# A change to a kernel

A Trainium2 kernel in raw Bass. Each change is traced through the code before it is run; then its result is given, and at the end why.

## The inputs

From the reference program:

~~~python
D_MODEL = 1024
BATCH = 1
SEQ = 512
DEPTH = 1
DEC_BATCH = 8
DEC_SEQ = 8
PAST_LEN = 2048
PAGE_SIZE = 128
HEAD_DIM = 64
MIX_WIDTH = D_MODEL
A_WIDTH = MIX_WIDTH // 2
B_WIDTH = MIX_WIDTH - A_WIDTH
A_HEADS = A_WIDTH // HEAD_DIM
B_HEADS = B_WIDTH // (2 * HEAD_DIM)
B_VDIM = 2 * HEAD_DIM
DILATIONS = ((128, 1), (512, 4), (2048, 16))
WINDOW_MAX = 2048
BAND_BLOCK = 128
D_FF = ((8 * D_MODEL // 3 + 127) // 128) * 128
ROPE_THETA = 10000.0
LN_EPS = 1e-5
RMS_EPS = 1e-5
DEEPNORM_ALPHA = (2.0 * DEPTH) ** 0.25
DEEPNORM_BETA = (8.0 * DEPTH) ** -0.25
FFN_RES = 0.5
N_ADA = 9
QKV_SPLITS = (A_WIDTH, 2 * A_WIDTH, 3 * A_WIDTH,
              3 * A_WIDTH + 2 * B_HEADS * HEAD_DIM,
              3 * A_WIDTH + 4 * B_HEADS * HEAD_DIM)
QKV_WIDTH = 3 * A_WIDTH + 4 * B_HEADS * HEAD_DIM + B_HEADS * B_VDIM
kernel_name = "hybrid_dilated_diff_attn_decoder_step"
_drawn_inputs = setup_inputs
def setup_inputs(seed: int = 0) -> dict:
    key = jax.random.key(seed)
    ks = jax.random.split(key, 24)
    f32 = jnp.float32
    n_pages = PAST_LEN // PAGE_SIZE
    n_pool = (DEC_BATCH * n_pages * 5) // 4
    w_buf = min(WINDOW_MAX, PAST_LEN)
    def nrm(k, shape, scale=1.0):
        return jax.random.normal(k, shape, f32) * scale
    perm = jax.random.permutation(ks[8], n_pool)
    page_table = perm[: DEC_BATCH * n_pages].reshape(DEC_BATCH, n_pages).astype(jnp.int32)
    return {
        "x_prompt": nrm(ks[0], (BATCH, SEQ, D_MODEL)),
        "x_sample": nrm(ks[1], (DEC_BATCH, DEC_SEQ, D_MODEL)),
        "c_prompt": nrm(ks[2], (BATCH, D_MODEL)),
        "c_sample": nrm(ks[3], (DEC_BATCH, D_MODEL)),
        "cache_win_k": nrm(ks[4], (DEPTH, DEC_BATCH, w_buf, A_HEADS, HEAD_DIM)),
        "cache_win_v": nrm(ks[5], (DEPTH, DEC_BATCH, w_buf, A_HEADS, HEAD_DIM)),
        "cache_diff_k": nrm(ks[6], (DEPTH, n_pool, PAGE_SIZE, B_HEADS, 2, HEAD_DIM)),
        "cache_diff_v": nrm(ks[7], (DEPTH, n_pool, PAGE_SIZE, B_HEADS, B_VDIM)),
        "page_table": page_table,
        "ln_g": 1.0 + nrm(ks[9], (DEPTH, 3, D_MODEL), 0.02),
        "ln_b": nrm(ks[10], (DEPTH, 3, D_MODEL), 0.02),
        "w_ada": nrm(ks[11], (DEPTH, D_MODEL, N_ADA * D_MODEL), D_MODEL ** -0.5),
        "b_ada": nrm(ks[12], (DEPTH, N_ADA * D_MODEL), 0.02),
        "ffn1_w_in": nrm(ks[13], (DEPTH, D_MODEL, 2 * D_FF), D_MODEL ** -0.5),
        "ffn1_w_out": nrm(ks[14], (DEPTH, D_FF, D_MODEL), DEEPNORM_BETA * D_FF ** -0.5),
        "ffn2_w_in": nrm(ks[15], (DEPTH, D_MODEL, 2 * D_FF), D_MODEL ** -0.5),
        "ffn2_w_out": nrm(ks[16], (DEPTH, D_FF, D_MODEL), DEEPNORM_BETA * D_FF ** -0.5),
        "w_qkv": nrm(ks[17], (DEPTH, D_MODEL, QKV_WIDTH), D_MODEL ** -0.5),
        "w_o": nrm(ks[18], (DEPTH, MIX_WIDTH, D_MODEL), DEEPNORM_BETA * MIX_WIDTH ** -0.5),
        "diff_lambda": nrm(ks[19], (DEPTH, 4, HEAD_DIM), 0.1),
        "subln_g": 1.0 + nrm(ks[20], (DEPTH, B_VDIM), 0.02),
    }
def setup_inputs(seed=0):
    import zlib
    import numpy as np
    out = dict(_drawn_inputs(seed))
    spreads = {}
    factors = {'diff_lambda': 3.619, 'subln_g': 29.619, 'cache_win_k': 3.828, 'cache_win_v': 3.541}
    for name, (base, spread) in spreads.items():
        noise = np.random.default_rng([zlib.crc32(name.encode()), seed]).standard_normal(out[name].shape)
        drawn = base * np.exp(spread * noise) if base else spread * noise
        out[name] = __import__('jax').numpy.asarray(drawn.astype(out[name].dtype))
    for name, factor in factors.items():
        out[name] = (out[name] * factor).astype(out[name].dtype)
    return out
~~~

## The kernel

This version passes the check below. Parts that the changes do not touch are left out, as marked.

~~~python
import math
from contextlib import ExitStack
import concourse.bass as bass
import numpy as np
from concourse import mybir
F32 = mybir.dt.float32
F32R = mybir.dt.float32r
I32 = mybir.dt.int32
ALU = mybir.AluOpType
ACT = mybir.ActivationFunctionType
AX_X = mybir.AxisListType.X
ds = bass.ds
P = 128
D = 1024
DB = D // P
NPR = 512
PT_ = NPR // P
NB = 8
NS = 8
NSM = NB * NS
T = NPR + NSM
TH = T // 2
# ... lines 23 to 26 left out
NC_ = 1 + NB
# ... lines 28 to 30 left out
QW = 512
E = 64
PAST = 2048
PAGE = 128
NPAGE = PAST // PAGE
# ... lines 36 to 40 left out
MASKED = -1e30
# ... lines 42 to 44 left out
FAR_J = 8
FAR_G = P // FAR_J
A_FAR = (PAST - DENSE) // 16 // FAR_G
A_TILES = A_FAR + A_NEAR
A_KEYS = A_TILES * P
A_CHUNKS = (3, 3, 2, 2)
B_CHUNKS = (4, 4, 4, 4)
KV_TILES = A_TILES + NPAGE
RING = KV_TILES // 2
NEWW = 2 * NSM - NS
# ... lines 55 to 76 left out
    new = np.full((P, 2, NEWW), MASKED, np.float32)
    own = query - np.arange(NS)[None, :]
# ... lines 79 to 84 left out
def build(nc, x_prompt, x_sample, c_prompt, c_sample, win_k, win_v, diff_k, diff_v, page_table, ln_g, ln_b,
# ... lines 86 to 88 left out
    with ExitStack() as ctx:
        sems = {}
        def sem(name):
            if name not in sems:
                sems[name] = ctx.enter_context(nc.semaphore(name))
            return sems[name]
# ... lines 95 to 102 left out
        ident, _ = place("ident", [P, P])
        one_d, _ = place("one_d", [P, P])
        one_v, _ = place("one_v", [P, P])
        modT, _ = place("modT", [P, NM, DB, NC_])
        colT, _ = place("colT", [P, 128])
        stat, _ = place("stat", [P, 64])
# ... lines 109 to 120 left out
        tmp, _ = place("tmp", [P, 4, T])
        hreg = at[0]
        hhi, _ = place("hhi", [P, DB, T], F32R)
        hlo, hend = place("hlo", [P, DB, T], F32R)
# ... lines 125 to 143 left out
        QT, o = place("QT", [P, 8, T], offset=freg)
# ... lines 145 to 149 left out
        PTd, o3 = place("PTd", [P, NPAGE + 1, P], offset=PTo)
        S0, o3 = place("S0", [P, A_KEYS + NSM], offset=o3)
        assert o3 <= o
        k_ring, o4 = place("k_ring", [P, RING, QW], offset=o)
# ... lines 154 to 157 left out
        v_ring, o = place("v_ring", [P, RING, QW], offset=hreg)
        KC, o = place("KC", [P, 4, QW], offset=o)
        QB, o = place("QB", [P, 2, 4, 32], offset=o)
        On, o = place("On", [P, P], offset=o)
        part, o = place("part", [P, 4, NS], offset=o)
# ... lines 163 to 165 left out
        S = (S0, S1)
# ... lines 167 to 206 left out
        ps = ctx.enter_context(nc.psum_tensor("ps", [P, 8, 512], F32))
        block = ctx.enter_context(nc.Block())
        def pairs(eng, n, body, tail=0, head=1):
# ... lines 210 to 216 left out
        STANDARD = 9
# ... lines 218 to 224 left out
        wo = Weights("w_o", DB, DB * P, qkv)
# ... lines 226 to 232 left out
        def split_hi(ph, c, slot):
            n = c // 2 * 16 if isinstance(c, int) else (c - slot) * 8
            nc.scalar.wait_ge(ph.landed[slot], 8 * ph.base + n + 16)
            if not (isinstance(c, int) and c < 2):
                nc.scalar.wait_ge(ph.used, ph.base + c - 1)
            elif ph.before:
                nc.scalar.wait_ge(ph.before.used, ph.before.base + ph.before.chunks)
            w = ph.width
            nc.scalar.activation(whi[:, slot, 0:w], w32[:, slot, 0:w], ACT.Copy).then_inc(ph.hi, 1)
        def split_lo(ph, c, slot):
            nc.vector.wait_ge(ph.hi, ph.base + c + 1)
            w = ph.width
            nc.vector.tensor_tensor(wlo[:, slot, 0:w], w32[:, slot, 0:w], whi[:, slot, 0:w].bitcast(F32),
                                    ALU.subtract).then_inc(ph.lo, 1)
# ... lines 247 to 324 left out
            def lower(d):
                eng.wait_ge(sem("step_rest"), st * DB + d + 1)
                eng.activation(hlo[:, d, 0:NPR], tmp[:, d % 2, 0:NPR], ACT.Identity, bias=modT[:, 3 * st, d, 0:1],
                               scale=1.0).then_inc(sem("step_hlo"), 1)
# ... lines 329 to 374 left out
            def lower(i):
                eng.wait_ge(sem("t_hi"), 4 * f + i)
                eng.tensor_tensor(sumlo[:, i - 1], t(i), sumhi[:, i - 1].bitcast(F32), ALU.subtract).then_inc(sem("t_lo"), 1)
# ... lines 378 to 475 left out
                eng.wait_ge(sem("cols"), 2)
# ... lines 477 to 646 left out
        def project_scalar(st, ph, i_ln, after):
# ... lines 648 to 681 left out
            eng.activation(tmp[:, 0, 2 * TQ:3 * TQ], tmp[:, 0, TQ:2 * TQ], ACT.Sqrt, bias=stat[:, 5:6],
                           scale=1.0).then_inc(sem("step_std"), 1)
# ... lines 684 to 727 left out
        def standard_scalar(j):
            eng = nc.scalar
            last = j == STANDARD - 1
# ... lines 731 to 748 left out
        def standard_vector(j):
            eng = nc.vector
            last = j == STANDARD - 1
# ... lines 752 to 801 left out
        def landed_by(g, i):
            part_ = loads_of(g)[i]
# ... lines 804 to 816 left out
        def ring_loads(f, w_in, w_out):
# ... lines 818 to 821 left out
            for g, (ffn, kind, n) in enumerate(GROUPS):
# ... lines 823 to 828 left out
                for i in (A11, S2, S3) if kind == "out" else (A11, S1, A12, A22):
# ... lines 830 to 835 left out
                    if kind == "out":
                        half, d = divmod(n, DB)
                        k0 = half * HB + 4 * i
                        src = wo_[:, k0:k0 + blocks_of(g, i), d * P:(d + 1) * P]
                    else:
                        k0, c0 = (4 if i in (A12, A22) else 0), (FF if i in (S1, A22) else 0) + n * P
                        src = wi[:, k0:k0 + 4, c0:c0 + P]
                    dst = ring_raw[g % 2][i][:, 0:blocks_of(g, i), :]
                    eng.dma_start(dst, src).then_inc(landed_sem(g, i), 16)
        def ring_sums(g):
# ... lines 846 to 848 left out
            def free(i):
# ... lines 850 to 925 left out
        def second_unit_tensor():
            pe = nc.tensor
            g = group_of(1, "in", 1)
            for i in operands(g):
                pe.wait_ge(sem("g_lo"), count_before(g, i) + 1)
                k0, bank = (4 if i in (A12, A22) else 0), standard_banks(1, 1) + (2 if i in (S1, A22) else 0)
                for k in range(4):
                    for h in range(2):
                        cols = slice(h * TH, (h + 1) * TH)
# ... lines 935 to 940 left out
        def unit_tensor(f, u):
# ... lines 942 to 949 left out
            bank = {A11: a, S2: b, S3: c, S1: b, A12: a, S4: b, A22: c}
# ... lines 951 to 975 left out
        def out_blocks(g, banks, hooks):
            pe = nc.tensor
            for i in operands(g):
                pe.wait_ge(sem("g_lo"), count_before(g, i) + 1)
                for k in range(blocks_of(g, i)):
# ... lines 981 to 983 left out
                    for h in range(2):
                        cols = slice(h * TH, (h + 1) * TH)
# ... lines 986 to 1247 left out
        def ada_vector(i):
            eng = nc.vector
            eng.wait_ge(sem("mod_turned"), i + 1)
            src = ps[:, 6 + i % 2, 0:256].rearrange("p (h j c) -> p j h c", h=2, j=4)[:, :, :, 0:NC_]
            dst = modT[:, i, :, :].rearrange("p (j h) c -> p j h c", h=2)
# ... lines 1253 to 1305 left out
            pe.wait_ge(sem("cols"), 1)
# ... lines 1307 to 1335 left out
            eng.tensor_copy(colT[:, 0:121], ps[:, 7, 0:121]).then_inc(sem("cols"), 1)
            eng.wait_ge(sem("cols"), 1)
            eng.wait_ge(sem("rows_turned"), 3)
            eng.tensor_copy(xT[:, :, NPR:T], ps[:, 3, :].rearrange("p (k s) -> p k s", s=NSM)).then_inc(sem("cols"), 1)
# ... lines 1340 to 1347 left out
            eng.wait_ge(sem("cols"), 2)
        ROTS = (0, 1, 3, 4)
        VS = (2, 5)
# ... lines 1351 to 1365 left out
        def qkv_sync(load):
# ... lines 1367 to 1374 left out
            def store(g):
                op, os_ = (flat(a) for a in outs[g])
                for t in range(PT_ + 1):
# ... lines 1378 to 1382 left out
                    src = rot[0:n, t, :] if g in ROTS else V[0:n, VS.index(g), t, :]
                    dst = op[t * P:(t + 1) * P, :] if t < PT_ else os_
# ... lines 1385 to 1473 left out
        def qkv_tensor():
# ... lines 1475 to 1477 left out
            for g in range(6):
                for c in range(4):
                    if 4 * g + c >= BY_SLICE:
# ... lines 1481 to 1484 left out
                        for t in range(PT_ + 1):
                            if c == 0 and 5 * g + t >= 6:
                                g0, t0 = divmod(5 * g + t - 6, 5)
# ... lines 1488 to 1508 left out
        def qkv_scalar():
            eng = nc.scalar
            def copy_turned(g, t):
# ... lines 1512 to 1514 left out
                dst = (QT if g in (0, 3) else KT)[:, 4 * (g // 3):4 * (g // 3) + 4, t * P:t * P + n]
                src = ps[:, 6 + r % 2, :].rearrange("p (f t) -> p f t", f=4)[:, :, 0:n]
# ... lines 1517 to 1536 left out
        def qkv_vector():
# ... lines 1538 to 1547 left out
            def rotate(g, t):
# ... lines 1549 to 1556 left out
                src = (both if t == PT_ else ps[:, qkv_bank(g, t), :]).rearrange("p (h e) -> p h e", e=E // 2)
# ... lines 1558 to 1585 left out
        QUARTERS = 8
        LAG = 5
        DRAIN = 6
        HEADS = 4 * 2 + 4
        CH = (A_CHUNKS, B_CHUNKS)
# ... lines 1591 to 1596 left out
        def landed_at(b, m, c):
            return 16 * (b * (DMAS[0][c] + DMAS[1][c]) + DMAS[0][c] + m * DMAS[1][c])
        def first_tile(i):
            return sum(CH[k // 4][k % 4] for k in range(i))
        def ring_tile(i, k):
            return (first_tile(i) + k) % RING
        def freed_quarters(b, i):
# ... lines 1604 to 1607 left out
            return QUARTERS * run + max(k for k in range(QUARTERS) if first_tile(k) <= tile) + 1
        def positive(n):
            return not isinstance(n, int) or n > 0
        def back(b, i, lag):
            return (b, i - lag) if i >= lag else (b - 1, i - lag + QUARTERS)
        def alive(b):
            return not isinstance(b, int) or 0 <= b < NB
        def mixer_of(b, run):
            return run if not isinstance(b, int) else int(b >= 4)
        def over_sequences(eng, body):
            body(0, 0)
            with eng.Fori(1, 4) as b:
                body(b, 0)
# ... lines 1621 to 1627 stand in the diff
        def quarters(b):
            return range(QUARTERS if alive(b) else DRAIN)
        def step_of(pm, i):
            return divmod(i, 4) if pm == 0 else (i % 2, i // 2)
        def turn_of(pm, b, i):
            return QUARTERS * b + i if pm == 0 else 16 + 4 * b + i // 2
# ... lines 1634 to 1637 left out
        def ends_head(pm, i):
            return i % 4 == 3 if pm == 0 else i == 7
        def turned(pm, i):
            return PTp1 if pm == 0 and i >= 4 else PTp0
        def head_values(pm, i):
            return VH1 if pm == 0 and i >= 4 else VH0
# ... lines 1644 to 1651 stand in the diff
            near = [w[:, :, PAST - DENSE:PAST].rearrange("l b (p t) h e -> (l b) p t (h e)", t=A_NEAR) for w in (win_k, win_v)]
            pool = [diff_k.rearrange("l n p h c e -> (l n) p (h c e)"), diff_v.rearrange("l n p h v -> (l n) p (h v)")]
            def load(b, i, is_v):
                m, c = divmod(i, 4)
                n, tile = CH[m][c], tile0(m, c)
# ... lines 1657 to 1664 stand in the diff
                ring = v_ring if is_v else k_ring
                s = sem(f"{'kv'[is_v]}_landed{c}")
                if m == 0 and tile < A_FAR:
                    for k in range(n):
                        src = far[is_v][ds(b, 1), tile + k, :, 0:FAR_J, :].rearrange("a g j c -> (a g) j c")
                        eng.dma_start(ring[:, ring_tile(i, k), :], src).then_inc(s, 16)
                elif m == 0:
                    t0, r0 = tile - A_FAR, ring_tile(i, 0)
                    src = near[is_v][ds(b, 1), :, t0:t0 + n, :].rearrange("a p t c -> (a p) t c")
                    eng.dma_start(ring[:, r0:r0 + n, :], src).then_inc(s, 16)
# ... lines 1675 to 1681 stand in the diff
            def body(b, run):
                for i in quarters(b):
# ... lines 1684 to 1689 stand in the diff
        def attend_pool():
            eng = nc.gpsimd
            eng.memset(stat[:, 6:7], 0.0).then_inc(sem("d_zero"), 1)
            eng.wait_ge(qkv.used, qkv.chunks)
            eng.memset(QB[:], 0.0).then_inc(sem("d_zero"), 1)
# ... lines 1695 to 1697 left out
            def body(b, run):
                pm = mixer_of(b, run)
                for i in quarters(b):
                    if not alive(b):
                        continue
                    m, c = divmod(i, 4)
                    n = QUARTERS * b + i
                    if c == 0:
                        if positive(n - 4):
                            eng.wait_ge(sem("d_sc"), n - 4)
                        for h in range(2):
                            r = slice(h * E, (h + 1) * E)
                            eng.tensor_copy(QB[r, m, :, h * NS:(h + 1) * NS],
                                            QT[r, 4 * m:4 * m + 4, ds(b * NS + NPR, NS)]).then_inc(sem("d_qb"), 1)
                        eng.wait_ge(sem("d_qb"), 4 * b + 2 * m + 2)
                    h, q = step_of(pm, i)
                    r = slice(h * E, (h + 1) * E)
                    if positive(n - 1):
                        eng.wait_ge(sem("p_score"), n - 1)
                    eng.tensor_copy(QP[r, h, q % 2, :], QT[r, ds(b, 1), q * P:(q + 1) * P].rearrange("p a t -> p (a t)")).then_inc(sem("p_query"), 1)
                    eng.wait_ge(sem("p_query"), n + 1)
                    if pm == 1 and i == 6 or pm == 0 and i in (2, 6):
                        hd = head_of(pm, b, i)
                        if positive(hd - (pm == 0)):
                            eng.wait_ge(sem("p_pv"), hd - (pm == 0))
                        if isinstance(b, int) and b == 0 and i == 2:
                            wait_value(eng, 5, PT_ - 1)
                        if pm == 1:
                            src = V[:, 1, 0:PT_, ds(b * P - 4 * P, P)]
                        else:
                            src = V[:, 0, 0:PT_, ds(b * P + i // 4 * E, E)]
                        eng.tensor_copy(head_values(pm, i)[:, :, 0:(P if pm else E)], src).then_inc(sem("p_values"), 1)
                        eng.wait_ge(sem("p_values"), hd + 1)
            over_sequences(eng, body)
        def attend_tensor():
# ... lines 1733 to 1735 left out
            def turn_keys(b, i, f):
                m, c = divmod(i, 4)
                nt, kw = CH[m][c], P
                q = QUARTERS * b + i
                if f == 0:
                    pe.wait_ge(sem(f"k_landed{c}"), landed_at(b, m, c))
                if positive(2 * q + f // 2):
                    pe.wait_ge(sem("d_kcv" if f % 2 else "d_kca"), 2 * q + f // 2)
                for k in range(nt):
                    mm = pe.transpose(ps[:, f % 2, k * kw:(k + 1) * kw], k_ring[:, ring_tile(i, k), f * P:(f + 1) * P], ident[0:kw, 0:kw])
                mm.then_inc(sem("d_kt"), 1)
            def scores(b, i):
                m, c = divmod(i, 4)
                w, q = chunk_keys(m, c), QUARTERS * b + i
                pe.wait_ge(sem("d_kca"), 2 * q + 2)
                pe.wait_ge(sem("d_kcv"), 2 * q + 2)
                if positive(q):
                    pe.wait_ge(sem("d_smax"), q)
                for f in range(4):
                    mm = pe.matmul(ps[32 * f:32 * f + 32, 2, 0:w], QB[:, m, f, :], KC[:, f, 0:w], start=True, stop=True,
                                   tile_position=(0, 32 * f))
                mm.then_inc(sem("d_sc"), 1)
            def scores_new(b, i):
                m = i // 4
                pe.wait_ge(sem("d_qb"), 4 * b + 2 * m + 2)
                pe.wait_ge(sem("p_max"), QUARTERS * b + i + 1)
                for f in range(4):
# ... lines 1763 to 1774 stand in the diff
                else:
# ... lines 1776 to 1783 stand in the diff
                pe.wait_ge(sem(f"v_landed{c}"), landed_at(b, m, c))
                pe.wait_ge(sem("d_ptc"), 5 * u + c + 2)
                if c == 0 and positive(2 * u):
                    pe.wait_ge(sem("d_out"), 2 * u)
                for k in range(CH[m][c]):
                    tile = tile0(m, c) + k
# ... lines 1790 to 1796 stand in the diff
                            pe.matmul(ps[32 * f:32 * f + 32, 4, 0:P], PTd[0:NSM, NPAGE, 32 * f:32 * f + 32],
                                      V[0:NSM, m, PT_, f * P:(f + 1) * P], start=False, stop=False,
                                      tile_position=(0, 32 * f), skip_group_check=True)
                mm.then_inc(sem("d_pv"), 1)
            def prompt_score(b, i, pm):
                h, q = step_of(pm, i)
                n, w = QUARTERS * b + i, (q + 1) * P
                pe.wait_ge(sem("p_query"), n + 1)
                if positive(n):
# ... lines 1806 to 1810 left out
            def prompt_turn(b, i, pm):
                h, q = step_of(pm, i)
                r = turn_of(pm, b, i)
                pe.wait_ge(sem("p_norm"), r + 1)
                if positive(r):
                    pe.wait_ge(sem("p_copied"), r)
                src = (i - pm) % 4
                for kt in range(q + 1):
                    mm = pe.transpose(ps[:, 6, kt * P:(kt + 1) * P], PP[:, src, kt * P:(kt + 1) * P], ident[:])
                mm.then_inc(sem("p_turn"), 1)
            def prompt_values(b, i, pm):
                hd = head_of(pm, b, i)
                pe.wait_ge(sem("p_copied"), PT_ * hd + PT_)
                pe.wait_ge(sem("p_values"), hd + 1)
                if pm == 1 and positive(b - 4):
                    pe.wait_ge(sem("r_std"), b - 4)
                if positive(hd):
                    pe.wait_ge(sem("p_out"), hd)
                for kt in range(PT_):
                    wv = P if pm else E
                    out = ps[:, 7, kt * P:NPR] if pm else ps[i // 4 * E:(i // 4 + 1) * E, 7, kt * P:NPR]
                    mm = pe.matmul(out, head_values(pm, i)[:, kt, 0:wv], turned(pm, i)[:, kt, kt * P:NPR], start=(kt == 0), stop=(kt == PT_ - 1),
                                   skip_group_check=True)
                mm.then_inc(sem("p_pv"), 1)
            def body(b, run):
                for i in quarters(b):
# ... lines 1837 to 1844 left out
                    if i % 4 == 1 and alive(b - 1):
                        pe.wait_ge(sem("d_on"), 2 * (b - 1) + i // 4 + 1)
                        pe.transpose(ps[:, 4, P:2 * P], On[:], ident[:]).then_inc(sem("d_ot"), 1)
                    if alive(b):
                        prompt_score(b, i, mixer_of(b, run))
                    if alive(lb):
                        if li % 4 == 0 and alive(b):
                            pe.wait_ge(sem("d_smax"), QUARTERS * b + i)
                        turn_weights(lb, li, False)
                        if li % 4 == 0:
                            turn_weights(lb, li, True)
                    if alive(b):
                        turn_keys(b, i, 2)
                        turn_keys(b, i, 3)
                    if alive(b) and i % 4 == 0:
                        scores_new(b, i)
                    tb, ti = back(b, i, 1)
                    if alive(tb) and is_turn(mixer_of(tb, run), ti):
                        prompt_turn(tb, ti, mixer_of(tb, run))
                    if alive(lb):
                        values(lb, li)
                    if alive(b):
                        scores(b, i)
                    hb, hi_ = back(b, i, 2)
                    if alive(hb) and ends_head(mixer_of(hb, run), hi_):
                        prompt_values(hb, hi_, mixer_of(hb, run))
                    if norm_head(b, i, run, 3):
# ... lines 1872 to 1877 stand in the diff
            def evacuate(b, i, f):
                m, c = divmod(i, 4)
                w, q = chunk_keys(m, c), QUARTERS * b + i
                eng.wait_ge(sem("d_kt"), 4 * q + f + 1)
                if f == 0 and positive(q):
                    eng.wait_ge(sem("d_sc"), q)
                eng.activation(KC[:, f, 0:w], ps[:, 0, 0:w], ACT.Copy).then_inc(sem("d_kca"), 1)
            def prompt_exp(b, i, pm):
                n, w = QUARTERS * b + i, (step_of(pm, i)[1] + 1) * P
                eng.wait_ge(sem("p_neg"), n + 1)
                eng.activation(PP[:, i % 4, 0:w], PP[:, i % 4, 0:w], ACT.Exp, bias=col(12, i), scale=1.0,
                               accum_out=col(16, i)).then_inc(sem("p_exp"), 1)
            def prompt_copy(b, i, pm):
                h, q = step_of(pm, i)
                eng.wait_ge(sem("p_turn"), turn_of(pm, b, i) + 1)
                free = head_of(pm, b, i) - (pm == 0)
                if q == 0 and positive(free):
# ... lines 1895 to 1901 stand in the diff
                eng.wait_ge(sem("d_pt"), 5 * u + g + 1)
                if positive(4 * u + c - 3) and not new:
                    eng.wait_ge(sem("d_pv"), 4 * u + c - 3)
                if new:
# ... lines 1906 to 1912 stand in the diff
                eng.wait_ge(sem("d_neg"), 2 * b + m + 1)
                eng.activation(S[m][:, 0:w], S[m][:, 0:w], ACT.Exp, bias=stat[:, 41:42], scale=1.0,
                               accum_out=stat[:, 42:43]).then_inc(sem("d_exp"), 1)
            def body(b, run):
                for i in quarters(b):
                    lb, li = back(b, i, LAG)
                    tb, ti = back(b, i, 1)
                    if alive(b):
                        evacuate(b, i, 0)
                    if alive(lb):
                        copy_weights(lb, li, False)
                    if alive(lb) and li % 4 == 0:
                        copy_weights(lb, li, True)
                    if alive(b):
                        prompt_exp(b, i, mixer_of(b, run))
                        evacuate(b, i, 2)
                    if alive(tb) and is_turn(mixer_of(tb, run), ti):
                        prompt_copy(tb, ti, mixer_of(tb, run))
                    if i % 4 == 0 and alive(tb):
                        exp(tb, ti // 4)
                    if norm_head(b, i, run, 3):
                        eng.wait_ge(sem("p_out"), b + 4)
                        eng.activation(rms, QT[:, ds(b - 1, 1), 0:NPR].rearrange("p a t -> p (a t)"), ACT.Square).then_inc(sem("r_sq"), 1)
                    if norm_head(b, i, run, 4):
                        eng.wait_ge(sem("r_mean"), b - 4)
                        eng.activation(rms, ps[:, 7, :], ACT.Sqrt, bias=stat[:, 5:6], scale=1.0).then_inc(sem("r_std"), 1)
# ... lines 1939 to 1944 stand in the diff
            def evacuate(b, i, f):
                m, c = divmod(i, 4)
                w, q = chunk_keys(m, c), QUARTERS * b + i
                eng.wait_ge(sem("d_kt"), 4 * q + f + 1)
                if f == 1 and positive(q):
                    eng.wait_ge(sem("d_sc"), q)
                eng.tensor_copy(KC[:, f, 0:w], ps[:, 1, 0:w]).then_inc(sem("d_kcv"), 1)
            def prompt_top(b, i, pm):
                n, w = QUARTERS * b + i, (step_of(pm, i)[1] + 1) * P
                mask = (mask_b if pm else mask_a)[:, NPR - w:NPR]
                if positive(n):
                    eng.wait_ge(sem("p_neg"), n)
                eng.wait_ge(sem("p_score"), n + 1)
                eng.tensor_tensor_reduce(out=PP[:, i % 4, 0:w], in0=ps[:, 5, 0:w], in1=mask, scale=1.0, scalar=MASKED,
                                         op0=ALU.add, op1=ALU.max, accum_out=col(8, i)).then_inc(sem("p_max"), 1)
                eng.wait_ge(sem("p_max"), n + 1)
                eng.tensor_scalar(col(12, i), col(8, i), -1.0, None, ALU.mult).then_inc(sem("p_neg"), 1)
            def prompt_norm(b, i, pm):
# ... lines 1963 to 1965 left out
                eng.reciprocal(col(20, i), col(16, i)).then_inc(sem("p_rl"), 1)
                eng.wait_ge(sem("p_rl"), n + 1)
                own, first = PP[:, i % 4, 0:w], PP[:, (i - 1) % 4, 0:w]
                if pm == 0:
                    eng.tensor_scalar(own, own, col(20, i), None, ALU.mult).then_inc(sem("p_norm"), 1)
                elif h == 1:
                    eng.tensor_scalar(own, own, col(20, i), stat[:, 3:4], ALU.mult, ALU.mult).then_inc(sem("p_second"), 1)
# ... lines 1973 to 1975 left out
            def prompt_out(b, i, pm):
                h = i // 4
                r = slice(0, P) if pm == 1 else slice(h * E, (h + 1) * E)
                eng.wait_ge(sem("p_pv"), head_of(pm, b, i) + 1)
                eng.tensor_copy(QT[r, ds(b, 1), 0:NPR].rearrange("p a t -> p (a t)"), ps[r, 7, :]).then_inc(sem("p_out"), 1)
            def top(b, i):
                m, c = divmod(i, 4)
                w, o = chunk_keys(m, c), tile0(m, c) * P
                bias = past_a[:, o:o + w] if m == 0 else stat[:, 6:7].to_broadcast([P, w])
                eng.wait_ge(sem("d_sc"), QUARTERS * b + i + 1)
                eng.tensor_tensor_reduce(out=S[m][:, o:o + w], in0=ps[:, 2, 0:w], in1=bias, scale=1.0, scalar=MASKED,
                                         op0=ALU.add, op1=ALU.max, accum_out=stat[:, 32 + c:33 + c]).then_inc(sem("d_smax"), 1)
            def body(b, run):
                for i in quarters(b):
# ... lines 1990 to 1993 left out
                        eng.wait_ge(sem("d_rl"), u - 1)
                        eng.wait_ge(sem("d_pv"), 4 * (u - 2) + 4)
                        eng.tensor_scalar(On[:], ps[:, 4, 0:P], stat[:, 43 + m:44 + m], None, ALU.mult).then_inc(sem("d_on"), 1)
                    if alive(b):
                        evacuate(b, i, 1)
                    if c == 1 and alive(b - 1):
                        eng.wait_ge(sem("d_ot"), u - 1)
                        turned_o = ps[:, 4, P:2 * P].rearrange("p (f x) -> p f x", f=4)
                        cols = ds(b * NS + NPR - NS, NS)
                        if m == 0:
                            for h in range(2):
                                r = slice(h * E, (h + 1) * E)
                                eng.tensor_copy(QT[r, 0:4, cols], turned_o[r, :, h * NS:(h + 1) * NS]).then_inc(sem("d_out"), 1)
                        else:
                            eng.tensor_scalar(part[:], turned_o[:, :, NS:2 * NS], stat[:, 3:4], None, ALU.mult).then_inc(sem("d_out"), 1)
                            eng.wait_ge(sem("d_out"), 2 * (u - 2) + 1)
                            eng.tensor_tensor(QT[:, 4:8, cols], part[:], turned_o[:, :, 0:NS], ALU.add).then_inc(sem("d_out"), 1)
# ... lines 2011 to 2015 left out
                    if c == 1 and alive(pb):
                        eng.wait_ge(sem("d_exp"), u)
                        eng.reciprocal(stat[:, 44 - m:45 - m], stat[:, 42:43]).then_inc(sem("d_rl"), 1)
                    if alive(b):
                        evacuate(b, i, 3)
                        if c == 0:
                            eng.wait_ge(sem("d_snew"), u + 1)
                            if isinstance(b, int) and b == 0:
                                eng.wait_ge(sem("tables"), 4 * 16)
                            eng.tensor_tensor(S[m][:, o:o + NSM], ps[:, 5, 0:NSM], new_ab[:, m, NSM - NS - b * NS:2 * NSM - NS - b * NS],
                                              ALU.add).then_inc(sem("d_new"), 1)
                        prompt_norm(b, i, mixer_of(b, run))
                        if c == 1:
                            eng.wait_ge(sem("d_new"), u + 1)
                            eng.reduce_max(stat[:, 36:37], S[m][:, o:o + NSM], AX_X).then_inc(sem("d_mnew"), 1)
                    hb, hi_ = back(b, i, 3)
                    if alive(hb) and ends_head(mixer_of(hb, run), hi_):
# ... lines 2033 to 2038 stand in the diff
                            eng.wait_ge(sem("r_std"), b - 4)
                            eng.reciprocal(rms[:, cols], rms[:, cols]).then_inc(sem("r_rs"), 1)
                    if norm_head(b, i, run, reciprocal_quarters(b)[-1]):
                        eng.wait_ge(sem("r_rs"), 4 * b - 16)
# ... lines 2043 to 2067 stand in the diff
                        for hf in range(2):
                            m = block_products(wo, d, k, hhi, hlo, k, DB, 2 * d, hf)
                    if part_ == 1:
                        m.then_inc(wo.used, 1)
        def mix_scalar():
            eng = nc.scalar
# ... lines 2074 to 2113 stand in the diff
            return i if i < 6 else i - 6
        def wait_copied(eng, i):
            if i in BY_SCALAR:
                eng.wait_ge(sem("y_by_scalar"), BY_SCALAR.index(i) + 1)
            else:
                eng.wait_ge(sem("y_by_vector"), BY_VECTOR.index(i) + 1)
        def end_tensor():
            pe = nc.tensor
            def turn(i, k):
                kg, t = divmod(i, PT_ + 1)
                n = tokens(t)
                return pe.transpose(ps[0:n, end_bank(i), k * P:(k + 1) * P], xT[:, 4 * kg + k, t * P:t * P + n], ident[:])
# ... lines 2126 to 2134 left out
        def end_copy(eng, i):
# ... lines 2136 to 2138 left out
            dst, src = ytok[0:n, t, kg * 512:(kg + 1) * 512], ps[0:n, end_bank(i), :]
            if i in BY_SCALAR:
                eng.activation(dst, src, ACT.Copy).then_inc(sem("y_by_scalar"), 1)
            else:
                eng.tensor_copy(dst, src).then_inc(sem("y_by_vector"), 1)
# ... lines 2144 to 2152 left out
        def keep(eng, i):
            kg, t = divmod(i, PT_ + 1)
            cols = slice(kg * 512, (kg + 1) * 512)
            dst = y_prompt[0, t * P:(t + 1) * P, cols] if t < PT_ else y_sample.rearrange("b s d -> (b s) d")[:, cols]
# ... lines 2157 to 2191 left out
        def _(act):
# ... lines 2193 to 2202 left out
            project_scalar(1, wo, 1, group_of(1, "in", 0))
# ... lines 2204 to 2208 left out
        def _(dve):
            start_vector()
            split_lo(in1, 0, 0)
            split_lo(in1, 1, 1)
            modulate_vector(0)
            ffn_vector(0)
            dve.wait_ge(sem("mods"), NM)
            project_vector(0, None, 2, qkv)
# ... lines 2217 to 2223 stand in the diff
            project_vector(2, None, 8, None)
            end_vector()
        @block.tensor
        def _(pe):
            start_tensor()
# ... lines 2229 to 2232 left out
            project_tensor(1, wo, hhi, hlo)
# ... lines 2234 to 2259 left out
~~~

## The check

Each version is built for the chip and then run in the instruction-level simulator with its race detector on. The run must end, and the outputs must be finite and agree with the reference within bounds. A version can fail by a data race, a semaphore race, a deadlock, NaN or inf, wrong values, a read of memory that it has not written, or a refusal by the build. The simulator fills memory that was never written with NaN and refuses most reads of bytes that still belong to an earlier tile. The race detector takes semaphore waits and drains, with what follows from them, as order. Queue order serves between TensorE's matmuls and transposes, except in the row-tile case below; on another engine it does not order a compute instruction's write after an earlier compute instruction's read, whatever the distance. It also counts as data races, when nothing orders them, two engines on one PSUM bank and 32-partition quadrant, reads included; two matmuls from different row tiles of one tiling mode into one bank and quadrant; and two Pool instructions in which different Q7 cores both read or both write the same 16 partitions, the cores being counted from each operand's start partition. A wait on an engine's compute instruction covers its earlier compute instructions. Most reads of SBUF or PSUM bytes last written under another tensor's name are refused, padding included.

## Change 1, to the kernel above

~~~diff
--- before.py
+++ after.py
@@ -1621,7 +1621,6 @@
             body(4, 1)
             with eng.Fori(5, NB) as b:
                 body(b, 1)
-            body(NB, 1)
         def each_sequence(body):
             for b in range(NB + 1):
                 body(b, int(b >= 4))
@@ -1644,8 +1643,11 @@
         def norm_head(b, i, run, at_quarter):
             return run == 1 and not (isinstance(b, int) and b == 4) and i == at_quarter
         def reciprocal_quarters(b):
-            return (5, 6, 7, 7) if alive(b) else (4, 4, 5, 5)
+            return (5, 6, 6, 7)
         rms = VH1[:].rearrange("p a b -> p (a b)")
+        rms_last = k_ring[:, 5, :]
+        LAST = NB - 1
+        VALUES_LAST = 1
         def attend_loads():
             eng = nc.sync
             far = [w[:, :, 0:PAST - DENSE].rearrange("l b (t g j) h e -> (l b) t g j (h e)", j=16, g=FAR_G) for w in (win_k, win_v)]
@@ -1657,8 +1659,11 @@
                 if m == 1:
                     page = [eng.value_load(pages[0:1, ds(b * NPAGE + tile + k, 1)], min_val=0,
                                            max_val=diff_k.shape[1] - 1) for k in range(n)]
+                last = is_v and isinstance(b, int) and (b, i) == (LAST, 7)
                 free = freed_quarters(b, i)
-                if free and is_v:
+                if last:
+                    eng.wait_ge(sem("d_kt"), 4 * (QUARTERS * LAST + 6))
+                elif free and is_v:
                     eng.wait_ge(sem("d_pv"), free)
                 elif free:
                     eng.wait_ge(sem("d_kt"), 4 * free)
@@ -1675,7 +1680,8 @@
                 else:
                     for k in range(n):
                         src = pool[is_v][ds(page[k], 1), :, :].rearrange("a p c -> (a p) c")
-                        eng.dma_start(ring[:, ring_tile(i, k), :], src).then_inc(s, 16)
+                        dst = k_ring[:, VALUES_LAST + k, :] if last else ring[:, ring_tile(i, k), :]
+                        eng.dma_start(dst, src).then_inc(s, 16)
             return load
         def attend_sync(load):
             eng = nc.sync
@@ -1684,6 +1690,8 @@
                     if alive(b) and (b, i) not in ((0, 0), (0, 1), (0, 2), (0, 3), (0, 4)):
                         load(b, i, 0)
                     vb, vi = back(b, i, LAG)
+                    if b == NB and vi > 5:
+                        vi = 13 - vi
                     if alive(vb) and (vb, vi) not in ((0, 0), (0, 1), (0, 2), (0, 3)):
                         load(vb, vi, 1)
             each_sequence(body)
@@ -1763,12 +1771,17 @@
                     mm = pe.matmul(ps[32 * f:32 * f + 32, 5, 0:NSM], QB[:, m, f, :], KT[:, 4 * m + f, NPR:T], start=True, stop=True,
                                    tile_position=(0, 32 * f))
                 mm.then_inc(sem("d_snew"), 1)
-            def turn_weights(b, i, new):
+            def turn_weights(b, i, new, bank=3):
                 m, c = divmod(i, 4)
                 u = 2 * b + m
                 if c == 0 and not new:
                     pe.wait_ge(sem("d_exp"), u + 1)
-                if not new and positive(5 * u + c):
+                if bank != 3:
+                    pe.wait_ge(sem("d_kca"), 2 * QUARTERS * NB)
+                    pe.wait_ge(sem("d_kcv"), 2 * QUARTERS * NB)
+                elif isinstance(b, int) and (b, i) == (LAST, 7):
+                    pe.wait_ge(sem("d_ptc"), 5 * u + 1)
+                elif not new and positive(5 * u + c):
                     pe.wait_ge(sem("d_ptc"), 5 * u + c + (c > 0))
                 if new:
                     mm = pe.transpose(ps[0:NSM, 2, 0:P], S[m][:, WID[m]:WID[m] + NSM], ident[:])
@@ -1776,8 +1789,12 @@
                     t0, kw = tile0(m, c), P
                     for k in range(CH[m][c]):
                         o = (t0 + k) * P
-                        mm = pe.transpose(ps[0:kw, 3, k * P:(k + 1) * P], S[m][:, o:o + kw], ident[:])
+                        mm = pe.transpose(ps[0:kw, bank, k * P:(k + 1) * P], S[m][:, o:o + kw], ident[:])
                 mm.then_inc(sem("d_pt"), 1)
+            def tile_of(b, i, k):
+                if isinstance(b, int) and (b, i) == (LAST, 7):
+                    return k_ring[:, VALUES_LAST + k, :]
+                return v_ring[:, ring_tile(i, k), :]
             def values(b, i):
                 m, c = divmod(i, 4)
                 u = 2 * b + m
@@ -1790,7 +1807,7 @@
                     kw = P
                     for f in range(4):
                         mm = pe.matmul(ps[32 * f:32 * f + 32, 4, 0:P], PTd[0:kw, tile, 32 * f:32 * f + 32],
-                                       v_ring[:, ring_tile(i, k), f * P:(f + 1) * P], start=(tile == 0), stop=(tile == sum(CH[m]) - 1),
+                                       tile_of(b, i, k)[:, f * P:(f + 1) * P], start=(tile == 0), stop=(tile == sum(CH[m]) - 1),
                                        tile_position=(0, 32 * f), skip_group_check=True)
                     if tile == 0:
                         for f in range(4):
@@ -1872,6 +1889,24 @@
                         pe.wait_ge(sem("r_sq"), b - 4)
                         pe.matmul(ps[:, 7, :], one_v[:], rms, start=True, stop=True).then_inc(sem("r_mean"), 1)
             over_sequences(pe, body)
+            def turn_out(m):
+                pe.wait_ge(sem("d_on"), 2 * LAST + m + 1)
+                pe.transpose(ps[:, 4, P:2 * P], On[:], ident[:]).then_inc(sem("d_ot"), 1)
+            turn_weights(LAST, 3, False)
+            prompt_turn(LAST, 7, 1)
+            values(LAST, 3)
+            prompt_values(LAST, 7, 1)
+            turn_out(0)
+            turn_weights(LAST, 4, False)
+            turn_weights(LAST, 4, True)
+            turn_weights(LAST, 5, False, 0)
+            turn_weights(LAST, 6, False, 1)
+            pe.wait_ge(sem("r_sq"), 4)
+            pe.matmul(ps[:, 7, :], one_v[:], rms_last, start=True, stop=True).then_inc(sem("r_mean"), 1)
+            turn_weights(LAST, 7, False)
+            for i in range(4, 8):
+                values(LAST, i)
+            turn_out(1)
         def attend_scalar():
             eng = nc.scalar
             col = lambda k, i: stat[:, k + i % 4:k + i % 4 + 1]
@@ -1895,7 +1930,7 @@
                     eng.wait_ge(sem("p_pv"), free)
                 src = ps[:, 6, 0:(q + 1) * P].rearrange("p (k t) -> p k t", t=P)
                 eng.activation(turned(pm, i)[:, 0:q + 1, q * P:(q + 1) * P], src, ACT.Copy).then_inc(sem("p_copied"), 1)
-            def copy_weights(b, i, new):
+            def copy_weights(b, i, new, bank=3):
                 m, c = divmod(i, 4)
                 u = 2 * b + m
                 g = 1 if new else c + (c > 0)
@@ -1906,7 +1941,7 @@
                     eng.activation(PTd[0:NSM, NPAGE, :], ps[0:NSM, 2, 0:P], ACT.Copy).then_inc(sem("d_ptc"), 1)
                 else:
                     t0, nt, kw = tile0(m, c), CH[m][c], P
-                    eng.activation(PTd[0:kw, t0:t0 + nt, :], ps[0:kw, 3, 0:nt * P].rearrange("p (t r) -> p t r", r=P),
+                    eng.activation(PTd[0:kw, t0:t0 + nt, :], ps[0:kw, bank, 0:nt * P].rearrange("p (t r) -> p t r", r=P),
                                    ACT.Copy).then_inc(sem("d_ptc"), 1)
             def exp(b, m):
                 w = WID[m] + NSM
@@ -1939,6 +1974,18 @@
             for g in (1, 4):
                 eng.wait_ge(sem(f"kept{g}"), 16 * (PT_ + 1))
             over_sequences(eng, body)
+            copy_weights(LAST, 3, False)
+            prompt_copy(LAST, 7, 1)
+            exp(LAST, 1)
+            eng.wait_ge(sem("p_out"), HEADS)
+            eng.activation(rms_last, QT[:, LAST, 0:NPR], ACT.Square).then_inc(sem("r_sq"), 1)
+            copy_weights(LAST, 4, False)
+            copy_weights(LAST, 4, True)
+            copy_weights(LAST, 5, False, 0)
+            copy_weights(LAST, 6, False, 1)
+            eng.wait_ge(sem("r_mean"), 4)
+            eng.activation(rms_last, ps[:, 7, :], ACT.Sqrt, bias=stat[:, 5:6], scale=1.0).then_inc(sem("r_std"), 1)
+            copy_weights(LAST, 7, False)
         def attend_vector():
             eng = nc.vector
             col = lambda k, i: stat[:, k + i % 4:k + i % 4 + 1]
@@ -2033,6 +2080,15 @@
                         prompt_out(hb, hi_, mixer_of(hb, run))
                     if alive(b):
                         top(b, i)
+                    if alive(b) and c == 3:
+                        eng.wait_ge(sem("d_smax"), QUARTERS * b + i + 1)
+                        eng.wait_ge(sem("d_mnew"), u + 1)
+                        if positive(u):
+                            eng.wait_ge(sem("d_neg"), u)
+                            eng.wait_ge(sem("d_rl"), u)
+                        eng.reduce_max(stat[:, 40:41], stat[:, 32:37], AX_X).then_inc(sem("d_mall"), 1)
+                        eng.wait_ge(sem("d_mall"), u + 1)
+                        eng.tensor_scalar(stat[:, 41:42], stat[:, 40:41], -1.0, None, ALU.mult).then_inc(sem("d_neg"), 1)
                     for piece, at_quarter in enumerate(reciprocal_quarters(b)):
                         if norm_head(b, i, run, at_quarter):
                             cols = slice(piece * P, (piece + 1) * P)
@@ -2043,25 +2099,70 @@
                         head = QT[:, ds(b - 1, 1), 0:NPR].rearrange("p a t -> p (a t)")
                         eng.scalar_tensor_tensor(out=head, in0=head, scalar=stat[:, 4:5], in1=rms,
                                                  op0=ALU.mult, op1=ALU.mult).then_inc(sem("r_rms"), 1)
-                    if alive(b) and c == 3:
-                        eng.wait_ge(sem("d_smax"), QUARTERS * b + i + 1)
-                        eng.wait_ge(sem("d_mnew"), u + 1)
-                        if positive(u):
-                            eng.wait_ge(sem("d_neg"), u)
-                            eng.wait_ge(sem("d_rl"), u)
-                        eng.reduce_max(stat[:, 40:41], stat[:, 32:37], AX_X).then_inc(sem("d_mall"), 1)
-                        eng.wait_ge(sem("d_mall"), u + 1)
-                        eng.tensor_scalar(stat[:, 41:42], stat[:, 40:41], -1.0, None, ALU.mult).then_inc(sem("d_neg"), 1)
             eng.wait_ge(sem("d_zero"), 3)
-            each_sequence(body)
+            for b in range(NB):
+                body(b, int(b >= 4))
+            def weigh_out(m):
+                eng.wait_ge(sem("d_rl"), 2 * LAST + m + 1)
+                eng.wait_ge(sem("d_pv"), 4 * (2 * LAST + m) + 4)
+                eng.tensor_scalar(On[:], ps[:, 4, 0:P], stat[:, 43 + m:44 + m], None, ALU.mult).then_inc(sem("d_on"), 1)
+            turned_o = ps[:, 4, P:2 * P].rearrange("p (f x) -> p f x", f=4)
+            cols = slice(LAST * NS + NPR, LAST * NS + NPR + NS)
+            def keep_first():
+                eng.wait_ge(sem("d_ot"), 2 * LAST + 1)
+                for h in range(2):
+                    r = slice(h * E, (h + 1) * E)
+                    eng.tensor_copy(QT[r, 0:4, cols], turned_o[r, :, h * NS:(h + 1) * NS]).then_inc(sem("d_out"), 1)
+            def keep_second():
+                eng.wait_ge(sem("d_ot"), 2 * LAST + 2)
+                eng.tensor_scalar(part[:], turned_o[:, :, NS:2 * NS], stat[:, 3:4], None, ALU.mult).then_inc(sem("d_out"), 1)
+                eng.wait_ge(sem("d_out"), 4 * LAST + 3)
+                eng.tensor_tensor(QT[:, 4:8, cols], part[:], turned_o[:, :, 0:NS], ALU.add).then_inc(sem("d_out"), 1)
+            def invert(piece):
+                eng.wait_ge(sem("r_std"), 4)
+                own = rms_last[:, piece * P:(piece + 1) * P]
+                eng.reciprocal(own, own).then_inc(sem("r_rs"), 1)
+            def lower(d):
+                eng.wait_ge(sem("m_hhi"), d + 1)
+                eng.tensor_tensor(hlo[:, d, :], QT[:, d, :], hhi[:, d, :].bitcast(F32), ALU.subtract).then_inc(sem("m_hlo"), 1)
+            weigh_out(0)
+            prompt_out(LAST, 7, 1)
+            keep_first()
+            eng.wait_ge(sem("d_exp"), 2 * NB)
+            eng.reciprocal(stat[:, 44:45], stat[:, 42:43]).then_inc(sem("d_rl"), 1)
+            invert(0)
+            invert(1)
+            split_lo(wo, 0, 0)
+            invert(2)
+            weigh_out(1)
+            lower(0)
+            keep_second()
+            lower(1)
+            invert(3)
+            split_lo(wo, 1, 1)
+            lower(2)
+            lower(3)
+            eng.wait_ge(sem("r_rs"), 4 * NB - 16)
+            head = QT[:, LAST, 0:NPR]
+            eng.scalar_tensor_tensor(out=head, in0=head, scalar=stat[:, 4:5], in1=rms_last,
+                                     op0=ALU.mult, op1=ALU.mult).then_inc(sem("r_rms"), 1)
+            eng.wait_ge(sem("m_std"), 1)
+            eng.reciprocal(tmp[:, 1, 0:4 * NSM], tmp[:, 1, 0:4 * NSM]).then_inc(sem("m_rms"), 1)
+            eng.wait_ge(sem("m_rms"), 1)
+            eng.scalar_tensor_tensor(out=QT[:, 4:8, NPR:T], in0=QT[:, 4:8, NPR:T], scalar=stat[:, 4:5],
+                                     in1=tmp[:, 1, 0:4 * NSM].rearrange("p (f s) -> p f s", f=4),
+                                     op0=ALU.mult, op1=ALU.mult).then_inc(sem("m_rms"), 1)
+            for d in range(4, DB):
+                lower(d)
         def mix_pair():
             pe = nc.tensor
-            pe.wait_ge(sem("m_sq"), 1)
-            pe.matmul(ps[:, 5, 0:4 * NSM], one_v[:], tmp[:, 0, 0:4 * NSM], start=True, stop=True).then_inc(sem("m_mean"), 1)
             for part_ in range(2):
                 for d in range(2):
                     if part_ == 0:
                         pe.wait_ge(wo.lo, wo.base + d + 1)
+                    if part_ == 0 and d == 1:
+                        pe.wait_ge(sem("m_sq"), 1)
+                        pe.matmul(ps[:, 5, 0:4 * NSM], one_v[:], tmp[:, 0, 0:4 * NSM], start=True, stop=True).then_inc(sem("m_mean"), 1)
                     for k in range(4 * part_, 4 * part_ + 4):
                         if d == 0:
                             pe.wait_ge(sem("m_hlo"), k + 1)
@@ -2074,40 +2175,22 @@
             def upper(d):
                 eng.activation(hhi[:, d, :], QT[:, d, :], ACT.Copy).then_inc(sem("m_hhi"), 1)
             split_hi(wo, 0, 0)
+            eng.wait_ge(sem("d_out"), 4 * LAST + 2)
+            eng.wait_ge(sem("d_pv"), QUARTERS * LAST + 6)
+            upper(0)
+            upper(1)
+            split_hi(wo, 1, 1)
+            upper(2)
+            upper(3)
             eng.wait_ge(sem("d_out"), 4 * NB)
             eng.activation(tmp[:, 0, 0:4 * NSM].rearrange("p (f s) -> p f s", f=4), QT[:, 4:8, NPR:T],
                            ACT.Square).then_inc(sem("m_sq"), 1)
-            upper(0)
-            upper(1)
             eng.wait_ge(sem("m_mean"), 1)
             eng.activation(tmp[:, 1, 0:4 * NSM], ps[:, 5, 0:4 * NSM], ACT.Sqrt, bias=stat[:, 5:6], scale=1.0).then_inc(sem("m_std"), 1)
-            split_hi(wo, 1, 1)
-            upper(2)
-            upper(3)
             eng.wait_ge(sem("m_rms"), 2)
             eng.wait_ge(sem("r_rms"), 4)
             for d in range(4, DB):
                 upper(d)
-        def mix_vector():
-            eng = nc.vector
-            def lower(d):
-                eng.wait_ge(sem("m_hhi"), d + 1)
-                eng.tensor_tensor(hlo[:, d, :], QT[:, d, :], hhi[:, d, :].bitcast(F32), ALU.subtract).then_inc(sem("m_hlo"), 1)
-            split_lo(wo, 0, 0)
-            lower(0)
-            lower(1)
-            eng.wait_ge(sem("r_rms"), 4)
-            split_lo(wo, 1, 1)
-            lower(2)
-            lower(3)
-            eng.wait_ge(sem("m_std"), 1)
-            eng.reciprocal(tmp[:, 1, 0:4 * NSM], tmp[:, 1, 0:4 * NSM]).then_inc(sem("m_rms"), 1)
-            eng.wait_ge(sem("m_rms"), 1)
-            eng.scalar_tensor_tensor(out=QT[:, 4:8, NPR:T], in0=QT[:, 4:8, NPR:T], scalar=stat[:, 4:5],
-                                     in1=tmp[:, 1, 0:4 * NSM].rearrange("p (f s) -> p f s", f=4),
-                                     op0=ALU.mult, op1=ALU.mult).then_inc(sem("m_rms"), 1)
-            for d in range(4, DB):
-                lower(d)
         BY_SCALAR = (0, 1, 2, 5, 7, 9)
         BY_VECTOR = (3, 4, 6, 8)
         def end_bank(i):
@@ -2217,7 +2300,6 @@
             modulate_vector(1)
             qkv_vector()
             attend_vector()
-            mix_vector()
             project_vector(1, wo, 5, group_of(1, "in", 0))
             modulate_vector_sums()
             ffn_vector(1)
~~~

### Trace

1. The hunks, in order.
- `over_sequences` loses `body(NB, 1)`, so the Tensor and Scalar drain is hand-written.
- `reciprocal_quarters` becomes `(5, 6, 6, 7)`. New names are `rms_last = k_ring[:, 5, :]`, `LAST = 7`, `VALUES_LAST = 1`.
- `load`: values of (7,7) go to k_ring slots 1..4, and the `d_pv` wait is replaced by `d_kt >= 4 * (8*7 + 6)` = 248. `attend_sync` swaps quarters 6 and 7 in the drain.
- `turn_weights`/`copy_weights` gain `bank`. `tile_of` selects k_ring for (7,7).
- Tensor, Scalar and Vector drains: banks 0, 1, 2, 3, 4, 6, 7 and semaphores d_*, p_*, r_*.
- The Vector `d_mall`/`d_neg` block moves before the reciprocals.
- mix: `mix_vector` is folded into the Vector drain; `upper(0..3)` moves ahead of the `m_sq` square; the mean matmul moves to d == 1.

2. Ring numbers. `A_CHUNKS` sums to 10 and there are 16 pages, so `KV_TILES` is 26 and `RING` is 13. First tiles are 0, 3, 6, 8, 10, 14, 18, 22. For b = 7, quarter 5 takes slots 1..4, quarter 6 takes 5..8, quarter 7 takes 9..12.

3. May the DMA overwrite k_ring 1..4? Those are the keys of quarter 5. `d_kt` rises by 4 a quarter, so 248 means quarters up to (7,5) are turned. No later key load exists, and the reader uses the same name, `k_ring[:, VALUES_LAST + k, :]`. The bytes are free.

4. Is `rms_last` (slot 5, keys of quarter 6) free? Scalar waits `p_out >= HEADS` (12). `prompt_out(LAST, 7, 1)` waits `p_pv` 12, which PE issues after turning (7,6). `r_sq` orders the matmul read, and `r_mean` 4 orders the Sqrt overwrite.

5. Sync order at b = 8: vi runs 3, 4, 5, then 7, then 6. Quarter 5 replaces tiles 1..4 of this sequence, so it waits `d_pv` 58; quarter 6 replaces 5..8 and waits `d_pv` 60. No load waits on something that needs a later one.

6. What did the removed wait of (7,7) carry? Tiles 22..25 minus 13 are 9..12, in quarters 3 and 4, so the old wait was `d_pv >= 61`. That implied `values(7,3)` had finished. `values(b, i)` begins with `pe.wait_ge(sem(f"v_landed{c}"), landed_at(b, m, c))`, and the semaphore is named by c only: quarters 3 and 7 both use `v_landed3`. The old wait therefore also kept (7,7)'s increments behind PE's wait for (7,3).

7. Does the new wait keep that order? `d_kt` 248 is met in body b = 7 at i = 5. PE runs `values(LAST, 3)` only in the drain, after all turns of (7,6) and (7,7). The loads before (7,7) on Sync wait at most `d_pv` 58, which is `values(7,1)`, at i = 6. None of these shows that PE has passed the `v_landed3` wait for (7,3), nor that (7,3) has landed.

8. Real numbers. The (7,3) chunk is tiles 8 and 9; if near, as one DMA, with four page DMAs for m = 1, `landed_at(7, 0, 3)` is 16·(7·5 + 1) = 576. The four (7,7) DMAs add 64 to the same semaphore. Issued on one queue, they may complete in mixed order: the Trainium skill's DMA page says completion is not FIFO per issuing engine, and that two in-flight DMAs sharing a semaphore can pass a wait before the first has landed. So 576 can be reached with part of (7,3) missing. Whatever `DMAS[0][3]` is exactly, both loads share the count.

9. Does another line separate them? The swap puts (7,6) after (7,7), so its `d_pv` 60 comes too late. Loads (7,4) and (7,5) use `v_landed0` and `v_landed1`. For the unchanged quarters the ring waits do it: quarter 4 needs quarter 0, quarter 5 needs 1, quarter 6 needs 3. Only (7,7) lost its guard. The suspicion stands.

10. Remaining places: weights. `turn_weights(LAST, 5, False, 0)` and bank 1 wait `d_kca`/`d_kcv` 128 = 2·64, every evacuation. (7,7) in bank 3 waits `d_ptc` 76, the copy of (7,4). The copies wait `d_pt` 76..80, each after `values(7,3)` on PE, so PTd is free. Bank 2 is covered by `d_exp` 16, hence `d_neg` 16 and `d_smax` 64.

11. Bank 4. `turn_out(0)` waits `d_on` 15; `values(7,4)` waits `d_out` 30, which `keep_first` supplies after reading. `weigh_out(1)` rewrites On after `d_ot` 15. `stat[44]` was last read by unit 13, and Vector later waited `d_ot` 14, which follows `d_on` 14.

12. Early `upper(0..3)`: hhi starts where v_ring starts. Four blocks of 2304 bytes reach 9216, slots 0..4, holding quarters 4 and 5; `d_pv >= 62` covers both. hlo starts at 18432, slots 9..12 and KC: slots 10..12 are quarter 4, slot 9 is (7,3), and (7,7) no longer sits there. Quarter 6 lies under hhi 4..7, which wait `m_rms` 2, after `keep_second`. `part` under hlo 7 is covered by `d_out` 32 through `m_hhi`.

13. Deadlock walk. `prompt_out` precedes `keep_first`, so `p_out` 12 frees Square, the mean, Sqrt, then (7,7)'s turn and copy. `split_hi(wo, 0, 0)` follows and frees `split_lo`. `weigh_out(1)` needs `d_pv` 64 and depends on no later Vector work. The `m_mean` matmul sits after d = 0's four products, which need `m_hlo` 4; Vector issues `lower(3)` before waiting `m_std`. No cycle. `r_rs` reaches 12 + 4 = 16.

14. The moved `d_neg` block still follows `top`, and its waits are unchanged. The two pieces at quarter 6 still wait `r_std`.

15. Weighing. Space, banks and order elsewhere close. The unguarded place is `v_landed3`: the (7,7) value DMAs increment it while PE's wait for (7,3) may still be open, so different increments can meet that wait. The missing order holds on every schedule. The forecast is a semaphore race, with a remaining chance that the detector regards same-queue DMA increments as ordered.

Verdict before the run: it fails with a semaphore race (chance of passing: 21 in 100).

### Result

The version failed with a semaphore race.

~~~text
SemaphoreRace: PE (I-18735) waits for semaphore $148 v_landed3 >= 576, which can be met by SP (I-4146) (incremented it to 576) and also by SP (I-4317) (incremented it to 640): on hardware the wait may pass after either.
~~~

## Trying a fix

Steps 6 to 9 found this fault: PE's wait `v_landed3 >= 576` is for (7,3); SP's increment to 640 comes from the last (7,7) page DMA. A repair must order all (7,7) increments behind those to 576, without restoring the later `d_pv` wait.

~~~diff
--- before.py
+++ after.py
@@ -1664,4 +1664,5 @@
                 if last:
                     eng.wait_ge(sem("d_kt"), 4 * (QUARTERS * LAST + 6))
+                    eng.wait_ge(sem(f"v_landed{c}"), landed_at(b, 0, c))
                 elif free and is_v:
                     eng.wait_ge(sem("d_pv"), free)
~~~

SP now issues the (7,7) DMAs only after `v_landed3` reaches 576, so their increments follow every increment that PE's wait counts. The (7,3) load is already issued and waits for no later load, so no cycle appears. Counts and space stay the same. The remaining risk is a second fault that this race hid, likely in left-out code that reuses `k_ring` bytes or the weight buffers near the drain. Chance of passing: 77 in 100.

The patched version passed the check.

The run confirms that the added wait closes the race and that the counts agree; nothing was run on a chip. The patch cures the fault. It gives up the overlap of the (7,7) DMAs with (7,3) still in flight. "A repair must order all (7,7) increments behind those to 576" is too strong: order after PE's wait, or a separate semaphore, would also serve. The feared second fault did not show.

## Why change 1 failed

The deciding rule is the race detector's, for a wait for at least a count: an increment that the wait does not count is safe when it is ordered after that wait, or after the increments that the wait counted. Before the change `free = freed_quarters(b, i)` gave `d_pv >= 61`, past the 60th value step, so PE's wait had already passed.

A chip could be harmed (not run). The Trainium skill's page "DMA: Bandwidth & Descriptors" says that two in-flight DMAs sharing one semaphore can let a wait pass before the first has landed.

The trace in hindsight. Step 7 decided it, and step 6 had named the lost guard; both hold, as do the counts of step 8. Step 8 left open whether (7,3) is one near DMA, because `A_FAR` and `DMAS` rest on left-out lines; the message fits one DMA there and four for (7,7). The result also settles step 15's doubt: the detector does not take increments of DMAs from the same queue as ordered. The pass of the patched version agrees with steps 10 to 14, which found no other fault.

To carry over. When a DMA is moved to another buffer and its wait for the old slot is dropped, check whether that wait also kept its increments behind an earlier wait on the same completion semaphore, or behind the increments which that earlier wait counts. If it did, the race is closed by something else that gives one of these two orders, or by a semaphore of its own for the DMA.
